# A change to a kernel

A Trainium2 kernel in raw Bass. Each change is traced through the code before it is run; then its result is given, and at the end why.

## The inputs

From the reference program:

~~~python
D_MODEL = 1024
BATCH = 1
SEQ = 1024
DEPTH = 2
DEC_BATCH = 8
DEC_SEQ = 4
PAST_LEN = 2048
PAGE_SIZE = 128
D_MIX = D_MODEL
D_A = D_MIX // 2
HEAD_A = 64
N_HEADS_A = D_A // HEAD_A
LORA_W = 64
LORA_A = 64
LORA_G = 128
D_A_PROJ = 3 * D_A + LORA_W + LORA_A + LORA_G
SPLITS_A = (D_A, 2 * D_A, 3 * D_A, 3 * D_A + LORA_W, 3 * D_A + LORA_W + LORA_A)
D_B = D_MIX - D_A
S5_GROUP = 16
N_GROUPS_B = D_B // S5_GROUP
S5_STATE = 64
D_IN_AB = D_A_PROJ + D_B
HEAD_C = 128
HALF_C = HEAD_C // 2
N_HEADS_C = D_MIX // HEAD_C
SCALE_C = HALF_C ** -0.5
Q_BLOCK = 128
D_FF = 4 * D_MODEL
RMS_EPS = 1e-6
GN_EPS = 64e-5
DECAY_SCALE = math.exp(-0.5)
LAMBDA_INIT = 0.8 - 0.6 * math.exp(-0.3 * 1)
NEG_INF = -1e30
F32 = jnp.float32
kernel_name = 'hybrid_rwkv7_s5_diffattn_decoder_step'
~~~

The reference program's inputs, by name, type and shape:

~~~text
x_prompt: float32 [1, 1024, 1024]
x_sample: float32 [8, 4, 1024]
state_shift: float32 [8, 1792]
state_wkv: float32 [8, 8, 64, 64]
state_ssm_re: float32 [8, 32, 64]
state_ssm_im: float32 [8, 32, 64]
cache_k: float32 [160, 128, 8, 128]
cache_v: float32 [160, 128, 8, 128]
page_table: int32 [8, 16]
c_prompt: float32 [1, 1024]
c_sample: float32 [8, 1024]
norm_mix: float32 [2, 1024]
norm_mlp: float32 [2, 1024]
norm_f: float32 [1024]
w_ada: float32 [2, 1024, 6144]
b_ada: float32 [2, 6144]
w_out: float32 [2, 1024, 1024]
w_up: float32 [2, 1024, 4096]
w_down: float32 [2, 4096, 1024]
w_in_ab: float32 [1024, 2304]
rwkv_mu: float32 [1792]
rwkv_w0: float32 [512]
rwkv_w_up: float32 [64, 512]
rwkv_a0: float32 [512]
rwkv_a_up: float32 [64, 512]
rwkv_g_up: float32 [128, 512]
rwkv_k_k: float32 [512]
rwkv_k_a: float32 [512]
rwkv_r_k: float32 [8, 64]
rwkv_lnx_w: float32 [512]
rwkv_lnx_b: float32 [512]
s5_lam_re: float32 [32, 64]
s5_lam_im: float32 [32, 64]
s5_log_dt: float32 [32]
s5_b_re: float32 [32, 64, 16]
s5_b_im: float32 [32, 64, 16]
s5_c_re: float32 [32, 16, 64]
s5_c_im: float32 [32, 16, 64]
s5_d: float32 [32, 16]
s5_w_glu: float32 [512, 512]
s5_b_glu: float32 [512]
diff_w_qkv: float32 [1024, 3072]
diff_lq1: float32 [64]
diff_lk1: float32 [64]
diff_lq2: float32 [64]
diff_lk2: float32 [64]
diff_subln: float32 [128]
~~~

## The kernel

This version passes the check below. Parts that the changes do not touch are left out, as marked.

~~~python
import math
from contextlib import ExitStack
import numpy as np
import concourse.bass as bass
from concourse import mybir
F32 = mybir.dt.float32
I32 = mybir.dt.int32
ALU = mybir.AluOpType
ACT = mybir.ActivationFunctionType
AX = mybir.AxisListType
P = 128
D = 1024
KT = D // P
TP, NB, TS = 1024, 8, 4
NS = NB * TS
T = TP + NS
CH = T // 3
CHUNKS = [(i * CH, (i + 1) * CH) for i in range(3)]
TILES = [(i * P, P) for i in range(TP // P)] + [(TP, NS)]
N_PAIR = 4
ZT = 14
C64 = 64
N_G, G_CH, S_ST = 32, 16, 64
L8 = 8
NC8 = TP // L8
H_C, PAGE, N_PAGES, N_POOL = 8, 128, 16, 160
EPS, GN_EPS = 1e-6, 64e-5
DECAY = math.exp(-0.5)
LAM0 = 0.8 - 0.6 * math.exp(-0.3)
NEG = -1e30
TWO_PI_HI = 6.28125
TWO_PI_LO = 2 * math.pi - TWO_PI_HI
ROUND = 1.5 * 2.0 ** 23
PI_IN = 3.1415925
VEC = {}
for _name, _rows in (("norm_mix", 16), ("norm_mlp", 16), ("norm_f", 8), ("rwkv_mu", 14), ("rwkv_w0", 4),
                     ("rwkv_a0", 4), ("rwkv_k_k", 4), ("rwkv_k_a", 4), ("rwkv_r_k", 4), ("rwkv_lnx_w", 4),
                     ("rwkv_lnx_b", 4), ("s5_b_glu", 4), ("diff_subln", 1)):
    VEC[_name] = (sum(n for _, n in VEC.values()), _rows)
N_VEC = sum(n for _, n in VEC.values())
SH_M, SC_M, G_M, SH_F, SC_F, G_F = range(0, 48, 8)
AT_ADA, AT_IN = 0, 48
AT_PAIRS = AT_IN + 1
AT_U = AT_PAIRS + 2 * N_PAIR
AT_GLU = AT_U + 2
AT_OUT = [AT_GLU + 1, None]
AT_MLP = [AT_OUT[0] + 4, None]
AT_QKV = AT_MLP[0] + 32
AT_OUT[1] = AT_QKV + 12
AT_MLP[1] = AT_OUT[1] + 4
N_ITEMS = AT_MLP[1] + 32
def weight_stream(w):
    def dense(src, k0, c0, n):
        return [[(src[k0:k0 + 1024, :], c0 + i * 256, 256)] for i in range(n)]
    def mlp(layer):
        return [x for q in range(4)
                for x in dense(w["w_up"][layer], 0, q * 1024, 4) + dense(w["w_down"][layer], q * 1024, 0, 4)]
    w_in = w["w_in_ab"]
    items = dense(w["w_ada"][0], 0, 0, 24) + dense(w["w_ada"][1], 0, 0, 24) + dense(w_in, 0, 1536, 1)
    for j in range(N_PAIR):
        items.append([(w_in, j * P, P), (w_in, 512 + j * P, P)])
        items.append([(w_in, 1024 + j * P, P)])
    items += dense(w_in, 0, 1792, 2) + [[(w["s5_w_glu"], 0, 512)]]
    items += dense(w["w_out"][0], 0, 0, 4) + mlp(0)
    items += dense(w["diff_w_qkv"], 0, 0, 12)
    items += dense(w["w_out"][1], 0, 0, 4) + mlp(1)
    assert len(items) == N_ITEMS
    return items
KIND = {step: kind for kind, steps in {
    "start": "step masks consts cond_sig silu vecs_turned cond_turned condT lam_dots lam_exps xin_turned xin_copied "
             "mod_sums mod_biased zb_zero",
    "norm": "squares squares_used std h_ready",
    "tile": "set_done set_free relu x_mid x_part x_ready hidden mixed weights_used zb_ready zb_used",
    "mix_in": "lora_ready sg_ready lw_sig a_ready g_ready kk_sq rk_prod lx e_lx e_l e_nl kk_norm gn_std s0_turned s0_copied "
              "sfin_turned sout_ready gn_sq mix_ready",
    "chunk": "tm_turned tm_ready grams gram_masked d2 d2_copied d4 d4_copied d8 d8_copied f4p f_level level_p1 "
             "level_copied level_p2 akkv m_ready rhs_ready xy xy_copied zq zq_copied tt tt_ready rw_free o_sample "
# ... lines 78 to 86 left out
    "rows": "y_row_turned y_row_copied",
}.items() for step in steps.split()}
class Ledger:
    def __init__(self, nc, ctx, known):
        self.nc, self.ctx, self.known = nc, ctx, known
        self.sems, self.count, self.at = {}, {}, {}
    def sem(self, name):
        if name not in self.sems:
            self.sems[name] = self.ctx.enter_context(self.nc.semaphore(name))
        return self.sems[name]
    def sig(self, engine, *steps, by=1):
        name = f"{engine}_{KIND.get(steps[0][0], steps[0][0])}"
        self.count[name] = self.count.get(name, 0) + by
        for step in steps:
            self.at[step] = (name, self.count[name])
        return self.sem(name), by
    def when(self, *step):
        if self.known is None:
            return self.sem("first_build"), 1
        name, value = self.known[step]
        return self.sem(name), value
    def own(self, engine, step):
        name = f"{engine}_{KIND.get(step[0], step[0])}"
        return self.sem(name), self.count[name]
class Region:
    def __init__(self, buf, size):
        self.buf, self.size, self.at = buf, size, 0
    def take(self, *shape, parts=P):
        n = int(np.prod(shape))
        assert self.at + n <= self.size, (self.at, n, self.size)
        ap = self.buf[0:parts, self.at:self.at + n]
        self.at += n
        if len(shape) == 1:
            return ap
        names = " ".join(f"d{i}" for i in range(len(shape)))
        return ap.rearrange(f"p ({names}) -> p {names}", **{f"d{i}": s for i, s in enumerate(shape)})
def mid(ap, n):
    return ap.unsqueeze(1).to_broadcast([ap.shape[0], n, ap.shape[1]])
def rep(ap, n):
    return ap.unsqueeze(len(ap.shape)).to_broadcast(list(ap.shape) + [n])
def smp(ap):
    return ap[:, TP:T].rearrange("p (b q) -> p b q", q=TS)
# ... lines 129 to 132 left out
GROUPS = [(g, [(2 * g * P, P), (2 * g * P + P, P)], P) for g in range(4)] + [(4, [(TP, NS)], NS)]
class Memory:
    def __init__(self, nc, ctx):
        def sb(name, shape, dt=F32):
            return ctx.enter_context(nc.sbuf_tensor(name, shape, dt))
        def tiles(buf):
            return buf[:, 0:KT * T].rearrange("p (k t) -> p k t", t=T)
        self.xbuf, self.hbuf, self.mbuf = (sb(n, [P, KT * T]) for n in ("xbuf", "hbuf", "mbuf"))
        self.xT, self.hT, self.mT = tiles(self.xbuf), tiles(self.hbuf), tiles(self.mbuf)
        self.ring = sb("ring", [P, 4, 2048])
        WORK = 15900
# ... lines 144 to 146 left out
        self.msk4 = sb("msk4", [NS, 4, NS])
        self.vecT = sb("vecT", [P, P])
        self.bT = sb("bT", [P, 96])
        self.modT = sb("modT", [P, 2, 48, 9])
        self.gain = sb("gain", [P, 2, 2, KT, 9])
        self.condT = sb("condT", [P, KT, 9])
        self.shiftT = sb("shiftT", [P, ZT, NB])
        self.lastz = sb("lastz", [P, ZT, 9])
        self.lam = sb("lam", [P, 8])
        self.eps = sb("eps", [P, 2])
        self.banks = ctx.enter_context(nc.psum_tensor("banks", [P, 8, 512], F32))
        self.spill = nc.dram_tensor("x_spill", (P, KT * T), F32, kind="Internal").ap()
        h = self.hbuf
        self.vrows = h[:, 7100:7228]
        self.brows, self.crows, self.csig = h[0:96, 0:P], h[0:9, 1024:2048], h[0:9, 6000:7024]
        self.srows = h[0:8, 2048:2048 + ZT * P]
        self.lrows = h[0:1, 4096:4352]
        self.sq = work[:, 0:2 * T].rearrange("p (i t) -> p i t", i=2)
        self.rstd = work[:, 2 * T:3 * T]
        r = Region(work, WORK)
        self.zb = r.take(1025 + 40)
        chunkwise = Region(work[:, 8:8 + 1024], 1024)
        self.XY, self.ZTt, self.QTt = chunkwise.take(2, 2, 2, C64), chunkwise.take(2, P), chunkwise.take(2, P)
        self.lora, self.sgd = r.take(T), r.take(T)
# ... lines 171 to 177 left out
        self.SOUT = r.take(9, C64)
        r = Region(self.xbuf, KT * T)
        self.LW, self.Lc, self.T1, self.KH, self.BH, self.rowm = (r.take(T) for _ in range(6))
        self.QO = self.LW
# ... lines 182 to 184 left out
        self.RHS = r.take(2, 2, 2, C64)
        r = Region(self.mbuf[:, 4 * T:8 * T], 4 * T)
        self.TM = r.take(2, 4, P)
        self.Dd, self.Dt, self.FF, self.FT = (r.take(4, P) for _ in range(4))
# ... lines 189 to 241 left out
    def mask(self, i, n=P):
        return self.msk4[:, i, :] if n == NS else self.msk[:, i, :]
    def vec(self, name, i=0):
        r = VEC[name][0] + i
        return self.vecT[:, r:r + 1]
    def slot(self, n):
        return self.ring[:, n % 4, :]
    def wblock(self, n, width=256, at=0):
        return self.slot(n)[:, at:at + 8 * width].rearrange("p (k m) -> p k m", k=8)
    def page(self, n):
        return self.ring[:, (n % 8) // 2, (n % 2) * 1024:(n % 2) * 1024 + 1024]
def decoder_step(nc, a, o, known):
    with ExitStack() as ctx:
        led = Ledger(nc, ctx, known)
        m = Memory(nc, ctx)
        block = ctx.enter_context(nc.Block())
        sync_program(nc, block, led, m, a, o)
        gpsimd_program(nc, block, led, m, a, o)
        tensor_program(nc, block, led, m)
        vector_program(nc, block, led, m)
        scalar_program(nc, block, led, m)
        return led.at
def sync_program(nc, block, led, m, a, o):
    sig, when = led.sig, led.when
    @block.sync
    def _(sp):
        def load(dst, src, step):
            sp.dma_start(dst, src).then_inc(*sig("dma", step, by=16))
        for name, (r, n) in VEC.items():
            src = a[name]
# ... lines 272 to 284 left out
        stream = weight_stream(a)
        def weights(first, last):
            for n in range(first, last):
                if n >= 4:
                    sp.wait_ge(*when("weights_used", n - 4))
                if n == AT_OUT[1]:
                    sp.wait_ge(*when("pages_done"))
                at = 0
                for src, c0, cols in stream[n]:
                    kt = src.shape[0] // P
                    dst = m.slot(n)[:, at:at + kt * cols].rearrange("p (k c) -> p k c", k=kt)
                    sp.dma_start(dst, src[:, c0:c0 + cols].rearrange("(k p) c -> p k c", p=P)) \
                      .then_inc(*sig(f"slot{n % 4}", ("weights_in", n), by=16))
                    at += kt * cols
        for i, (t0, n) in enumerate(TILES):
# ... lines 300 to 312 left out
        for b in range(NB):
            for kind, cache in enumerate(("cache_k", "cache_v")):
                for p in range(N_PAGES):
                    n = (b * 2 + kind) * N_PAGES + p
                    if n < 8:
                        sp.wait_ge(*when("weights_used", AT_OUT[1] - 4 + n // 2))
                    else:
                        sp.wait_ge(*when("page_used", n - 8))
# ... lines 321 to 327 left out
def gpsimd_program(nc, block, led, m, a, o):
    sig, when = led.sig, led.when
    @block.gpsimd
    def _(pool):
        def do(ins, *steps):
            steps = steps or (("step",),)
            ins.then_inc(*sig("pool", *steps))
            pool.wait_ge(*led.own("pool", steps[0]))
        def sel(ap, op, base, pattern, cm, fill=0.0):
            do(nc.gpsimd.affine_select(out=ap, in_=ap, compare_op=op, fill=fill, base=base,
                                       pattern=pattern, channel_multiplier=cm))
        def dma(dst, src, step):
            pool.dma_start(dst, src).then_inc(*sig("pooldma", step, by=16))
        do(nc.gpsimd.memset(m.ident[:, :], 0.0))
        sel(m.ident[:, :], ALU.not_equal, 0, [[-1, P]], 1, fill=1.0)
# ... lines 343 to 347 left out
        def block_diagonal(ap, n):
            blocks = ap.shape[1] // n
            v = ap.rearrange("p (b c) -> p b c", c=n)
            sel(v, ALU.is_ge, 0, [[-n, blocks], [0, n]], 1)
            sel(v, ALU.is_ge, n - 1, [[n, blocks], [0, n]], -1)
# ... lines 353 to 371 left out
        for j in range(N_PAIR):
# ... lines 373 to 379 left out
            dma(o["s_wkv"][:, 2 * j:2 * j + 2].rearrange("b h v k -> (h v) b k"), m.SOUT[:, 1:9, :], ("sout_out", j))
        pool.wait_ge(*when("mix_ready", N_PAIR - 1))
        pool.wait_ge(*when("sout_out", N_PAIR - 1))
        do(nc.gpsimd.memset(m.UsA, 0.0), ("usa_zero",))
        for h in range(2):
# ... lines 385 to 420 left out
            def rows(t):
                return t[0, t0:t0 + n].rearrange("t h d -> t (h d)")
            def srows(t):
                return t.rearrange("b q h d -> (b q) (h d)")
# ... lines 425 to 441 left out
def tensor_program(nc, block, led, m):
    sig, when = led.sig, led.when
    banks = m.banks
    @block.tensor
    def _(pe):
        def mm(out, lhsT, rhs, start=True, stop=True):
            return nc.tensor.matmul(out, lhsT, rhs, start=start, stop=stop)
        def tr(out, in_):
            k = in_.shape[0]
            return nc.tensor.transpose(out, in_, m.ident[0:k, 0:k])
        n_tile = [0]
        def ptile(lhs, rhs, kts=KT, used=None):
            n = n_tile[0]
            n_tile[0] += 1
            if n >= 2:
                pe.wait_ge(*when("set_free", n - 2))
            for k in range(kts):
                for c, (t0, t1) in enumerate(CHUNKS):
                    last = mm(banks[:, 3 * (n % 2) + c, 0:CH], lhs(k), rhs(k)[:, t0:t1], k == 0, k == kts - 1)
            last.then_inc(*sig("pe", ("set_done", n), *([("weights_used", used)] if used is not None else [])))
        def dense_tiles(n0, items, src):
            for n in range(n0, n0 + items):
                pe.wait_ge(*when("weights_in", n))
                for half in range(2):
                    w = m.wblock(n)[:, :, half * P:half * P + P]
                    ptile(lambda k: w[:, k, :], lambda k: src[:, k, :], used=n if half else None)
# ... lines 468 to 474 left out
        pe.wait_ge(*when("silu"))
        for k in range(KT):
            last = tr(banks[:, 1, k * 9:k * 9 + 9], m.crows[:, k * P:k * P + P])
        last.then_inc(*sig("pe", ("cond_turned",)))
        for i, (t0, n) in enumerate(TILES):
            pe.wait_ge(*when("xin", i))
            for half in range(2):
                if i:
                    pe.wait_ge(*when("xin_copied", i - 1, half))
                for q in range(4):
                    k = half * 4 + q
                    last = tr(banks[:, 6 + half, q * P:q * P + n], m.yrow[0:n, i % 2, k * P:k * P + P])
                last.then_inc(*sig("pe", ("xin_turned", i, half)))
        pe.wait_ge(*when("condT"))
        pe.wait_ge(*when("lam_exps"))
        mm(banks[:, 4, 0:2], m.mean1[0:1, :], m.lam[0:1, 2:4])
        for n in range(AT_ADA, AT_IN):
            pe.wait_ge(*when("weights_in", n))
            if n >= 2:
                pe.wait_ge(*when("mod_biased", n - 2))
            for half in range(2):
                for k in range(KT):
                    last = mm(banks[:, n % 2, half * 16:half * 16 + 9], m.wblock(n)[:, k, half * P:half * P + P],
                              m.condT[:, k, :], k == 0, k == KT - 1)
            last.then_inc(*sig("pe", ("mod_sums", n), ("weights_used", n)))
        pe.wait_ge(*when("mod_biased", AT_IN - 1))
        def norm_sums(tag):
            for k in range(KT):
                pe.wait_ge(*when("squares", tag, k))
                for c, (t0, t1) in enumerate(CHUNKS):
                    last = mm(banks[:, c, 0:CH], m.mean1[:, :], m.sq[:, k % 2, t0:t1], k == 0, k == KT - 1)
                last.then_inc(*sig("pe", ("squares_used", tag, k)))
        def free_banks():
            for n in (n_tile[0] - 2, n_tile[0] - 1):
                if n >= 0:
                    pe.wait_ge(*when("set_free", n))
        norm_sums((0, 0))
        pe.wait_ge(*when("h_ready", 0, 0))
        dense_tiles(AT_IN, 1, m.hT)
        for j in range(N_PAIR):
            rk, vv = AT_PAIRS + 2 * j, AT_PAIRS + 2 * j + 1
            pe.wait_ge(*when("weights_in", rk))
            ptile(lambda k: m.wblock(rk, P)[:, k, :], lambda k: m.hT[:, k, :])
            ptile(lambda k: m.wblock(rk, P, 1024)[:, k, :], lambda k: m.hT[:, k, :], used=rk)
            pe.wait_ge(*when("weights_in", vv))
            ptile(lambda k: m.wblock(vv, P)[:, k, :], lambda k: m.hT[:, k, :], used=vv)
            js = slice(j * P, j * P + P)
            pe.wait_ge(*when("lora_ready"))
            ptile(lambda k: m.lorw[0:64, 0, js], lambda k: m.lora[0:64, :], kts=1)
            ptile(lambda k: m.lorw[64:128, 0, js], lambda k: m.lora[64:128, :], kts=1)
            pe.wait_ge(*when("sg_ready"))
            ptile(lambda k: m.lorw[:, 1, js], lambda k: m.sgd, kts=1)
            pe.wait_ge(*when("kk_sq", j))
            ptile(lambda k: m.bd1[:, :], lambda k: m.T1, kts=1)
            pe.wait_ge(*when("rk_prod", j))
            ptile(lambda k: m.bd1[:, :], lambda k: m.T1, kts=1)
            pe.wait_ge(*when("s0_in", j))
            for b in range(NB):
                last = tr(banks[:, 6 + b // 4, (b % 4) * P:(b % 4) * P + P], m.S0in[:, b, :])
            last.then_inc(*sig("pe", ("s0_turned", j)))
            pe.wait_ge(*when("s0_copied", j))
            free_banks()
            for g, tl, n in GROUPS:
# ... lines 538 to 553 left out
        for half in range(2):
            n = AT_U + half
            pe.wait_ge(*when("weights_in", n))
            for q in range(12):
                i = half * 12 + q
# ... lines 559 to 564 left out
                for k in range(KT):
                    last = mm(out, m.hT[:, k, cols], m.wblock(n)[:, k, :], k == 0, k == KT - 1)
                last.then_inc(*sig("pe", ("u_done", i), *([("weights_used", n)] if q == 11 else [])))
        pe.wait_ge(*when("s5_in"))
        pe.wait_ge(*when("d_rows"))
# ... lines 570 to 583 left out
        for part in range(3):
            pe.wait_ge(*when("y_copied", 3, part))
        pe.wait_ge(*when("weights_in", AT_GLU))
        for ft in range(4):
            w = m.slot(AT_GLU).rearrange("p (k c) -> p k c", k=4)
            ptile(lambda k: w[:, k, ft * P:ft * P + P], lambda k: m.yT[:, k, :], kts=4,
                  used=AT_GLU if ft == 3 else None)
        def out_and_mlp(layer):
            pe.wait_ge(*when("mixed", layer))
            dense_tiles(AT_OUT[layer], 4, m.mT)
            free_banks()
            norm_sums((layer, 1))
            pe.wait_ge(*when("h_ready", layer, 1))
            for q in range(4):
                dense_tiles(AT_MLP[layer] + 8 * q, 4, m.hT)
                pe.wait_ge(*when("hidden", layer, q))
                dense_tiles(AT_MLP[layer] + 8 * q + 4, 4, m.mT)
            free_banks()
# ... lines 602 to 605 left out
        for n in range(AT_QKV + 8, AT_QKV + 12):
            pe.wait_ge(*when("weights_in", n))
            for i, (t0, cnt) in enumerate(TILES):
                e = (n - AT_QKV - 8) * 9 + i
                if e >= 2:
                    pe.wait_ge(*when("v_copied", e - 2))
                for k in range(KT):
                    last = mm(banks[0:cnt, 6 + e % 2, 0:256], m.hT[:, k, t0:t0 + cnt], m.wblock(n)[:, k, :],
                              k == 0, k == KT - 1)
                last.then_inc(*sig("pe", ("v_done", e), *([("weights_used", n)] if i == 8 else [])))
        free_banks()
        for i, (t0, cnt) in enumerate(TILES):
# ... lines 618 to 623 left out
        for half in range(2):
# ... lines 625 to 673 left out
    sig, when = led.sig, led.when
    banks = m.banks
# ... lines 676 to 678 left out
    def cell(bank, i, rows=n, cols=n):
        return banks[0:rows, bank, i * P:i * P + cols]
# ... lines 681 to 690 left out
            def two(bank):
                return banks[0:n, bank, t * 256:t * 256 + 256].rearrange("p (i t) -> p i t", i=2)[:, :, 0:n]
# ... lines 693 to 700 left out
        last = mm(cell(1, i), Dd[0:n, i, 0:n], Dt[0:n, i, 0:n])
# ... lines 702 to 704 left out
        last = mm(cell(7, i), PW[0:n, 0, i, 0:n], FF[0:n, i, 0:n])
# ... lines 706 to 731 left out
        last = mm(banks[0:n, 4, u * C64:u * C64 + C64], m.AKK[0:n, u, 0:n], TM[0:n, t, 2, h * C64:h * C64 + C64])
# ... lines 733 to 736 left out
        last = mm(cell(5, 2 * t + h, n, P), FF[0:n, 2 * t + h, 0:n], m.RHS[0:n, t, h, :, :])
# ... lines 738 to 740 left out
        def both_heads(bank):
            return banks[:, bank, 0:256].rearrange("p (h t) -> p h t", h=2)[:, :, 0:n]
# ... lines 743 to 745 left out
        last = mm(both_heads(2 + t), XY[0:n, t, 1, :, :], m.ARB[0:n, us, 0:n], False, True)
# ... lines 747 to 771 left out
        for half in range(2):
# ... lines 773 to 784 left out
    sig, when = led.sig, led.when
    banks = m.banks
# ... lines 787 to 794 left out
        last = tr(banks[:, gg // 2, c0 + 136:c0 + 144], m.UsA[:, g, 0:8, :].rearrange("p j n -> p (j n)"))
# ... lines 796 to 803 left out
        last = tr(banks[:, 6 + gg // 4, (gg % 4) * P:(gg % 4) * P + P], m.ABx[:, gg, :, :].rearrange("p j n -> p (j n)"))
# ... lines 805 to 807 left out
        last = tr(banks[:, 6 + gg // 4, (gg % 4) * P:(gg % 4) * P + P], m.ABy[:, gg, :, :].rearrange("p j n -> p (j n)"))
# ... lines 809 to 814 left out
        last = mm(banks[:, 4 + gg // 2, c0:c0 + 144], m.ETy[:, gg, :], m.UT[:, gg, :])
# ... lines 816 to 825 left out
        last = mm(outs, m.h0[:, 0, :, g], carry, False, True)
# ... lines 827 to 837 left out
    sig, when = led.sig, led.when
    banks = m.banks
    pe.wait_ge(*when("o_copied", 63))
    pe.wait_ge(*when("o_copied", 62))
    def turn_page(b, p):
        n = b * 2 * N_PAGES + p
        e = b * N_PAGES + p
        pe.wait_ge(*when("page_in", n))
        for half in range(2):
            if e:
                pe.wait_ge(*when("page_copied", e - 1, half))
            for q in range(4):
                h = half * 4 + q
                last = tr(banks[:, 4 + half, q * P:q * P + P], m.page(n)[:, h * P:h * P + P])
            last.then_inc(*sig("pe", ("page_turned", e, half), *([("page_used", n)] if half else [])))
# ... lines 853 to 858 left out
        def qh(h):
            return m.qpad[:, b % 2, h * 64:h * 64 + 64]
# ... lines 861 to 900 left out
def vector_program(nc, block, led, m):
    sig, when = led.sig, led.when
    banks, v = m.banks, nc.vector
    vec, mask = m.vec, m.mask
    @block.vector
    def _(ve):
        def do(ins, *steps):
            steps = steps or (("step",),)
            ins.then_inc(*sig("vector", *steps))
            ve.wait_ge(*led.own("vector", steps[0]))
        def tt(out, x, y, op, *steps):
            do(v.tensor_tensor(out, x, y, op), *steps)
        def ts(out, x, s1, o1, s2=None, o2=None, steps=()):
            do(v.tensor_scalar(out, x, s1, None, o1) if o2 is None else v.tensor_scalar(out, x, s1, s2, o1, o2), *steps)
        def stt(out, x, s, y, o1, o2, *steps):
            do(v.scalar_tensor_tensor(out=out, in0=x, scalar=s, in1=y, op0=o1, op1=o2), *steps)
        def cp(out, x, *steps):
            do(v.tensor_copy(out, x), *steps)
        def red(out, x, op, *steps):
            do(v.tensor_reduce(out, x, AX.X, op), *steps)
        n_tile = [0]
        def next_set():
            n = n_tile[0]
            n_tile[0] += 1
            return n, 3 * (n % 2)
        V_ = dict(ve=ve, do=do, tt=tt, ts=ts, stt=stt, cp=cp, red=red)
# ... lines 927 to 934 left out
        ve.wait_ge(*when("vecs_turned"))
        cp(m.vecT[:, 0:N_VEC], banks[:, 0, 0:N_VEC])
        cp(m.bT[:, :], banks[:, 0, 128:224])
        cp(m.shiftT[:, :, :], banks[:, 2, 0:ZT * NB].rearrange("p (k b) -> p k b", b=NB))
        ve.wait_ge(*when("cond_turned"))
        cp(m.condT[:, :, :], banks[:, 1, 0:72].rearrange("p (k b) -> p k b", b=9), ("condT",))
        ve.wait_ge(*when("params_in"))
        for i in range(2):
            q, k = m.lrows[:, 128 * i:128 * i + 64], m.lrows[:, 128 * i + 64:128 * i + 128]
            tt(q, q, k, ALU.mult)
            red(m.lam[0:1, i:i + 1], q, ALU.add, *([("lam_dots",)] if i else []))
        for n in range(48):
            layer, s = n // 24, (n % 24) * 2
            ve.wait_ge(*when("mod_sums", n))
            tt(m.modT[:, layer, s:s + 2, :], banks[:, n % 2, 0:32].rearrange("p (m b) -> p m b", b=16)[:, :, 0:9],
               rep(m.bT[:, layer * 48 + s:layer * 48 + s + 2], 9), ALU.add, ("mod_biased", n))
        cp(m.lam[:, 4:6], banks[:, 4, 0:2])
        tt(m.lam[:, 6:7], m.lam[:, 4:5], m.lam[:, 5:6], ALU.subtract)
        ts(m.lam[:, 6:7], m.lam[:, 6:7], -float(D), ALU.mult, -LAM0, ALU.add)
        for layer in range(2):
            for w, (sc, nm) in enumerate(((SC_M, "norm_mix"), (SC_F, "norm_mlp"))):
                r = VEC[nm][0] + 8 * layer
                g = m.gain[:, layer, w, :, :]
                ts(g, m.modT[:, layer, sc:sc + 8, :], 1.0, ALU.add)
                tt(g, g, rep(m.vecT[:, r:r + 8], 9), ALU.mult)
        def norm(layer, w):
            ve.wait_ge(*when("std", (layer, w)))
            do(v.reciprocal(m.rstd, m.rstd))
            for k in range(KT):
                h, x = m.hT[:, k, :], m.xT[:, k, :]
                last = [("h_ready", layer, w)] if k == KT - 1 else []
                if layer == 2:
                    stt(h, x, vec("norm_f", k), m.rstd, ALU.mult, ALU.mult, *last)
                    continue
                G, sh = m.gain[:, layer, w, k, :], m.modT[:, layer, (SH_M, SH_F)[w] + k, :]
                stt(h[:, 0:TP], x[:, 0:TP], G[:, 0:1], m.rstd[:, 0:TP], ALU.mult, ALU.mult)
                ts(h[:, 0:TP], h[:, 0:TP], sh[:, 0:1], ALU.add)
                tt(smp(h), smp(x), smp(m.rstd), ALU.mult)
                tt(smp(h), smp(h), rep(G[:, 1:9], TS), ALU.mult)
                tt(smp(h), smp(h), rep(sh[:, 1:9], TS), ALU.add, *last)
        norm(0, 0)
        ve.wait_ge(*when("spilled", 0))
# ... lines 977 to 980 left out
        def shifted(dst, zi, n):
            mu = vec("rwkv_mu", zi)
            z, zp = m.zb[:, 1:1 + TP], m.zb[:, 0:TP]
            s = m.zb[:, 1025:1065].rearrange("p (b q) -> p b q", q=5)
            ve.wait_ge(*when("zb_ready", n))
            tt(dst[:, 0:TP], zp, z, ALU.subtract)
            stt(dst[:, 0:TP], dst[:, 0:TP], mu, z, ALU.mult, ALU.add)
            tt(smp(dst), s[:, :, 0:4], s[:, :, 1:5], ALU.subtract)
            stt(smp(dst), smp(dst), mu, s[:, :, 1:5], ALU.mult, ALU.add, ("zb_used", n))
        shifted(m.lora, 12, next_set()[0])
        shifted(m.sgd, 13, next_set()[0])
        for j in range(N_PAIR):
# ... lines 993 to 1000 left out
            KK = KR[:, 0, :]
# ... lines 1002 to 1028 left out
            def ch(ap):
                return ap[:, 0:TP].rearrange("p (c t) -> p c t", t=C64)
# ... lines 1031 to 1060 left out
            do(v.reciprocal(T1, T1))
            tt(QO, QO, T1, ALU.mult)
            ts(QO, QO, vec("rwkv_lnx_w", j), ALU.mult, vec("rwkv_lnx_b", j), ALU.add)
            tt(QO, QO, m.BON, ALU.add)
            ve.wait_ge(*when("g_ready", j))
            tt(m.mT[:, j, :], QO, m.Gf, ALU.mult, ("mix_ready", j))
        vector_s5(nc, led, m, V_)
        for ft in range(4):
            n, s = next_set()
            ve.wait_ge(*when("glu_sig", ft))
            tt(m.mT[:, 4 + ft, :], m.yT[:, ft, :], m.sT, ALU.mult, ("glu_used", ft), *([("mixed", 0)] if ft == 3 else []))
        def residual(layer, gsec, tiles, final):
            for k in range(tiles):
                n, s = next_set()
                ve.wait_ge(*when("set_done", n))
                gate, x = m.modT[:, layer, gsec + k, :], m.xT[:, k, :]
                tail = TP - 2 * CH
                ps = banks[:, s + 2, tail:CH].rearrange("p (b q) -> p b q", q=TS)
# ... lines 1079 to 1081 left out
                tmp = m.rstd[:, 0:NS].rearrange("p (b q) -> p b q", q=TS)
                tt(tmp, ps, rep(gate[:, 1:9], TS), ALU.mult, ("set_free", n))
                tt(smp(x), smp(x), tmp, ALU.add, *([final] if k == tiles - 1 else []))
        def out_and_mlp(layer):
            ve.wait_ge(*when("x_back", layer))
            residual(layer, G_M, 8, ("x_mid", layer))
            norm(layer, 1)
            for q in range(4):
                for k in range(8):
                    n, s = next_set()
                    ve.wait_ge(*when("relu", n))
                    tt(m.mT[:, k, :], m.mT[:, k, :], m.mT[:, k, :], ALU.mult, *([("hidden", layer, q)] if k == 7 else []))
                residual(layer, G_F, 8, ("x_ready", layer + 1) if q == 3 else ("x_part", layer, q))
# ... lines 1095 to 1127 left out
def vector_rwkv_group(nc, led, m, V_, j, g, tl, n):
    when = led.when
    ve, do, tt, ts, stt, cp = (V_[x] for x in ("ve", "do", "tt", "ts", "stt", "cp"))
    banks, mask, ident = m.banks, m.mask, m.ident
# ... lines 1132 to 1137 left out
        def gram(bank, i):
            return banks[0:n, bank, 0:nt * 256].rearrange("p (t i c) -> p t i c", i=2, c=P)[:, :, i, 0:n]
# ... lines 1140 to 1148 left out
    F = FF[0:n, 0:k, 0:n]
    ts(F, Dt[0:n, 0:k, 0:n], -1.0, ALU.mult)
    tt(F, F, mid(ident[0:n, 0:n], k), ALU.add, ("gram_masked", j, g))
    def cells(bank):
        return banks[0:n, bank, 0:k * P].rearrange("p (u t) -> p u t", t=P)[:, :, 0:n]
# ... lines 1154 to 1189 left out
    TT, SBD, QO, WC = m.TT, m.SBD, m.QO, m.WC
# ... lines 1191 to 1208 left out
    for half in range(2):
# ... lines 1210 to 1222 left out
def vector_s5(nc, led, m, V_):
    when = led.when
    ve, do, tt, ts, stt, cp = (V_[x] for x in ("ve", "do", "tt", "ts", "stt", "cp"))
    banks, v = m.banks, nc.vector
    A, S, M = ALU.add, ALU.subtract, ALU.mult
# ... lines 1228 to 1253 left out
    def cmul(xr, xi, yr, yi, outr, outi, t1, t2):
        tt(t1, xr, yr, M)
        tt(t2, xi, yi, M)
        tt(t1, t1, t2, S)
        tt(t2, xr, yi, M)
        tt(outi, xi, yr, M)
        tt(outi, outi, t2, A)
        cp(outr, t1)
# ... lines 1262 to 1321 left out
        def power(xo, yo, xi, yi):
            tt(xo, xi, ar, M)
            tt(m.q1, yi, ai, M)
            tt(m.q2, xi, ai, M)
            tt(xo, xo, m.q1, S)
            tt(yo, yi, ar, M)
            tt(yo, yo, m.q2, A)
# ... lines 1329 to 1362 left out
        for half in range(2):
# ... lines 1364 to 1366 left out
        for half in range(2):
# ... lines 1368 to 1370 left out
        for half in range(4):
# ... lines 1372 to 1398 left out
    when = led.when
    ve, do, tt, ts, stt, cp, red = (V_[x] for x in ("ve", "do", "tt", "ts", "stt", "cp", "red"))
    banks, v, ident = m.banks, nc.vector, m.ident
# ... lines 1402 to 1414 left out
    nm = m.nmask[0:64, 7, :]
# ... lines 1416 to 1420 left out
    def qpad(b):
        if b >= 2:
            ve.wait_ge(*when("page_scored", (b - 2) * N_PAGES + 15))
        pad = m.qpad[:, b % 2, :].rearrange("p (h s) -> p h s", s=72)
        for c in range(2):
            cs = slice(64 * c, 64 * c + 64)
            cp(pad[cs, :, 4 * c:4 * c + 4], m.qTs[cs, :, b * 4:b * 4 + 4], *([("qpad", b)] if c else []))
# ... lines 1428 to 1464 left out
def scalar_program(nc, block, led, m):
    sig, when = led.sig, led.when
    banks, vec = m.banks, m.vec
    @block.scalar
    def _(ac):
        def do(ins, *steps):
            steps = steps or (("step",),)
            ins.then_inc(*sig("scalar", *steps))
            ac.wait_ge(*led.own("scalar", steps[0]))
        def act(out, x, f, *steps, bias=0.0, scale=1.0, accum=None):
            kw = {"accum_out": accum} if accum is not None else {}
            do(nc.scalar.activation(out, x, f, bias=bias, scale=scale, **kw), *steps)
        def cp(out, x, *steps):
            do(nc.scalar.copy(out, x), *steps)
        n_tile = [0]
        def next_set():
            n = n_tile[0]
            n_tile[0] += 1
            return n, 3 * (n % 2)
        ac.wait_ge(*when("params_in"))
        act(m.csig, m.crows, ACT.Sigmoid, ("cond_sig",))
        for i, (t0, n) in enumerate(TILES):
            for half in range(2):
                ac.wait_ge(*when("xin_turned", i, half))
                cp(m.xT[:, 4 * half:4 * half + 4, t0:t0 + n],
                   banks[:, 6 + half, :].rearrange("p (q t) -> p q t", q=4)[:, :, 0:n], ("xin_copied", i, half),
                   *([("xin_used", i)] + ([("x_ready", 0)] if i == 8 else []) if half else []))
        ac.wait_ge(*when("lam_dots"))
        act(m.lam[0:1, 2:4], m.lam[0:1, 0:2], ACT.Exp, ("lam_exps",))
        def squares(layer, w):
            for k in range(KT):
                if k >= 2:
                    ac.wait_ge(*when("squares_used", (layer, w), k - 2))
                act(m.sq[:, k % 2, :], m.xT[:, k, :], ACT.Square, ("squares", (layer, w), k))
            ac.wait_ge(*when("squares_used", (layer, w), KT - 1))
            for c, (t0, t1) in enumerate(CHUNKS):
                act(m.rstd[:, t0:t1], banks[:, c, 0:CH], ACT.Sqrt, *([("std", (layer, w))] if c == 2 else []),
                    bias=m.eps[:, 0:1])
        squares(0, 0)
        def roots(dst, step, **kw):
            n, s = next_set()
            ac.wait_ge(*when("set_done", n))
            for c, (t0, t1) in enumerate(CHUNKS):
                act(dst[:, t0:t1], banks[:, s + c, 0:CH], ACT.Sqrt, *([step, ("set_free", n)] if c == 2 else []), **kw)
        last_z = [None]
        def z_rows(zi):
            n, s = next_set()
            ac.wait_ge(*when("set_done", n))
            if last_z[0] is None:
                ac.wait_ge(*when("zb_zero"))
            else:
                ac.wait_ge(*when("zb_used", last_z[0]))
            last_z[0] = n
            sv = m.zb[:, 1025:1065].rearrange("p (b q) -> p b q", q=5)
            cp(sv[:, :, 0], m.shiftT[:, zi, :])
            cp(m.zb[:, 1:1 + CH], banks[:, s, 0:CH])
            cp(m.zb[:, 1 + CH:1 + 2 * CH], banks[:, s + 1, 0:CH])
            cp(m.zb[:, 1 + 2 * CH:1 + TP], banks[:, s + 2, 0:TP - 2 * CH])
            cp(sv[:, :, 1:5], banks[:, s + 2, TP - 2 * CH:CH].rearrange("p (b q) -> p b q", q=TS),
               ("zb_ready", n), ("set_free", n))
            cp(m.lastz[:, zi, 0:1], m.zb[:, TP:TP + 1])
            cp(m.lastz[:, zi, 1:9], sv[:, :, 4])
        z_rows(12)
        ac.wait_ge(*when("zb_used", last_z[0]))
        act(m.lora[0:64, :], m.lora[0:64, :], ACT.Tanh, ("lora_ready",))
        z_rows(13)
        ac.wait_ge(*when("zb_used", last_z[0]))
        act(m.sgd, m.sgd, ACT.Sigmoid, ("sg_ready",))
        for j in range(N_PAIR):
            for base in (0, 4, 8):
                z_rows(base + j)
            ac.wait_ge(*when(*(("mix_ready", j - 1) if j else ("spilled", 0))))
            for dst, func, bias, step in ((m.LW, ACT.Sigmoid, "rwkv_w0", "lw_sig"), (m.Af, ACT.Sigmoid, "rwkv_a0", "a_ready"),
                                          (m.Gf, None, None, "g_ready")):
                n, s = next_set()
                ac.wait_ge(*when("set_done", n))
                for c, (t0, t1) in enumerate(CHUNKS):
                    steps = [(step, j), ("set_free", n)] if c == 2 else []
                    if func is None:
                        cp(dst[:, t0:t1], banks[:, s + c, 0:CH], *steps)
                    else:
                        act(dst[:, t0:t1], banks[:, s + c, 0:CH], func, *steps, bias=vec(bias, j))
            roots(m.T1, ("kk_norm", j))
            next_set()
            ac.wait_ge(*when("lx", j))
            act(m.T1, m.T1, ACT.Exp, ("e_lx", j))
            act(m.KH, m.Lc, ACT.Exp, ("e_l", j))
            act(m.BH, m.Lc, ACT.Exp, ("e_nl", j), scale=-1.0)
            for g, tl, n in GROUPS:
                ac.wait_ge(*when("tm_turned", j, g))
                for t in range(len(tl)):
                    cp(m.TM[0:n, t, :, :], banks[0:n, t, :].rearrange("p (i f) -> p i f", i=4),
                       *([("tm_ready", j, g)] if t == len(tl) - 1 else []))
            next_set()
            roots(m.T1, ("gn_std", j), scale=1.0 / C64, bias=m.eps[:, 1:2])
        ac.wait_ge(*when("shift_turned"))
        ac.wait_ge(*when("mix_ready", 3))
# ... lines 1562 to 1697 left out
        for i, (t0, cnt) in enumerate(TILES):
            for half in range(2):
# ... lines 1700 to 1702 left out
                cp(m.yrow[0:cnt, i % 2, half * 512:half * 512 + 512], banks[0:cnt, 6 + half, :],
                   ("y_row_copied", i, half), *([("y_rows", i)] if half else []))
def scalar_sample_attention(nc, ac, led, m, act, cp):
    when = led.when
    banks = m.banks
# ... lines 1708 to 1721 left out
_OUTS = [("y_prompt", (1, 1024, 1024)), ("y_sample", (8, 4, 1024)), ("p_shift", (1, 1792)), ("p_wkv", (1, 8, 64, 64)),
# ... lines 1723 to 1725 left out
def kernel(**inputs):
# ... lines 1727 to 1729 left out
    def build(known):
        nc = bacc.Bacc("TRN2", target_bir_lowering=False, num_devices=1)
        a = {k[3:]: nc.dram_tensor(k, v.shape, mybir.dt.from_np(v.dtype), kind="ExternalInput").ap()
             for k, v in arrays.items()}
        o = {n: nc.dram_tensor(f"out_{n}", s, F32, kind="ExternalOutput").ap() for n, s in _OUTS}
        return nc, decoder_step(nc, a, o, known)
# ... lines 1736 to 1740 left out
~~~

## The check

Each version is built for the chip and then run in the instruction-level simulator with its race detector on. The run must end, and the outputs must be finite and agree with the reference within bounds. A version can fail by a data race, a semaphore race, a deadlock, NaN or inf, wrong values, a read of memory that it has not written, or a refusal by the build. The simulator fills memory that was never written with NaN and refuses most reads of bytes that still belong to an earlier tile.

## Change 1, to the kernel above

~~~diff
--- before.py
+++ after.py
@@ -39,9 +39,12 @@
     VEC[_name] = (sum(n for _, n in VEC.values()), _rows)
 N_VEC = sum(n for _, n in VEC.values())
 SH_M, SC_M, G_M, SH_F, SC_F, G_F = range(0, 48, 8)
-AT_ADA, AT_IN = 0, 48
+N_ADA, ADA_FIRST = 48, 8
+ADA_PAIR = (N_ADA - ADA_FIRST) // N_PAIR
+ADA_BATCH = (3, 3, ADA_PAIR - 6)
+AT_IN = ADA_FIRST
 AT_PAIRS = AT_IN + 1
-AT_U = AT_PAIRS + 2 * N_PAIR
+AT_U = AT_PAIRS + (2 + ADA_PAIR) * N_PAIR
 AT_GLU = AT_U + 2
 AT_OUT = [AT_GLU + 1, None]
 AT_MLP = [AT_OUT[0] + 4, None]
@@ -49,6 +52,15 @@
 AT_OUT[1] = AT_QKV + 12
 AT_MLP[1] = AT_OUT[1] + 4
 N_ITEMS = AT_MLP[1] + 32
+def at_pair(j):
+    return AT_PAIRS + (2 + ADA_PAIR) * j
+def at_ada(n):
+    return n if n < ADA_FIRST else at_pair((n - ADA_FIRST) // ADA_PAIR) + 2 + (n - ADA_FIRST) % ADA_PAIR
+def ada_batches(j):
+    n = ADA_FIRST + j * ADA_PAIR
+    for count in ADA_BATCH:
+        yield n, n + count
+        n += count
 def weight_stream(w):
     def dense(src, k0, c0, n):
         return [[(src[k0:k0 + 1024, :], c0 + i * 256, 256)] for i in range(n)]
@@ -56,10 +68,12 @@
         return [x for q in range(4)
                 for x in dense(w["w_up"][layer], 0, q * 1024, 4) + dense(w["w_down"][layer], q * 1024, 0, 4)]
     w_in = w["w_in_ab"]
-    items = dense(w["w_ada"][0], 0, 0, 24) + dense(w["w_ada"][1], 0, 0, 24) + dense(w_in, 0, 1536, 1)
+    ada = dense(w["w_ada"][0], 0, 0, 24) + dense(w["w_ada"][1], 0, 0, 24)
+    items = ada[:ADA_FIRST] + dense(w_in, 0, 1536, 1)
     for j in range(N_PAIR):
         items.append([(w_in, j * P, P), (w_in, 512 + j * P, P)])
         items.append([(w_in, 1024 + j * P, P)])
+        items += ada[ADA_FIRST + j * ADA_PAIR:ADA_FIRST + (j + 1) * ADA_PAIR]
     items += dense(w_in, 0, 1792, 2) + [[(w["s5_w_glu"], 0, 512)]]
     items += dense(w["w_out"][0], 0, 0, 4) + mlp(0)
     items += dense(w["diff_w_qkv"], 0, 0, 12)
@@ -68,7 +82,7 @@
     return items
 KIND = {step: kind for kind, steps in {
     "start": "step masks consts cond_sig silu vecs_turned cond_turned condT lam_dots lam_exps xin_turned xin_copied "
-             "mod_sums mod_biased zb_zero",
+             "mod_sums mod_copied mod_turned mod_biased zb_zero",
     "norm": "squares squares_used std h_ready",
     "tile": "set_done set_free relu x_mid x_part x_ready hidden mixed weights_used zb_ready zb_used",
     "mix_in": "lora_ready sg_ready lw_sig a_ready g_ready kk_sq rk_prod lx e_lx e_l e_nl kk_norm gn_std s0_turned s0_copied "
@@ -161,6 +175,7 @@
         self.brows, self.crows, self.csig = h[0:96, 0:P], h[0:9, 1024:2048], h[0:9, 6000:7024]
         self.srows = h[0:8, 2048:2048 + ZT * P]
         self.lrows = h[0:1, 4096:4352]
+        self.modrow = self.mbuf[0:9, 3 * T:3 * T + 256]
         self.sq = work[:, 0:2 * T].rearrange("p (i t) -> p i t", i=2)
         self.rstd = work[:, 2 * T:3 * T]
         r = Region(work, WORK)
@@ -485,19 +500,29 @@
                     k = half * 4 + q
                     last = tr(banks[:, 6 + half, q * P:q * P + n], m.yrow[0:n, i % 2, k * P:k * P + P])
                 last.then_inc(*sig("pe", ("xin_turned", i, half)))
+        def modulation(first, last):
+            for n in range(first, last + 1):
+                if n == first and n:
+                    pe.wait_ge(*when("mod_biased", n - 1))
+                elif n >= first + 2:
+                    pe.wait_ge(*when("mod_biased" if n >= first + 3 else "mod_copied", n - 3 if n >= first + 3 else n - 2))
+                if n < last:
+                    pe.wait_ge(*when("weights_in", at_ada(n)))
+                    for k in range(KT):
+                        ins = mm(banks[0:9, 6 + n % 2, 0:256], m.condT[:, k, :], m.wblock(at_ada(n))[:, k, :],
+                                 k == 0, k == KT - 1)
+                    ins.then_inc(*sig("pe", ("mod_sums", n), ("weights_used", at_ada(n))))
+                if n > first:
+                    pe.wait_ge(*when("mod_copied", n - 1))
+                    for h in range(2):
+                        ins = tr(banks[:, 6 + n % 2, 256 + h * 16:256 + h * 16 + 9], m.modrow[:, h * P:h * P + P])
+                    ins.then_inc(*sig("pe", ("mod_turned", n - 1)))
         pe.wait_ge(*when("condT"))
         pe.wait_ge(*when("lam_exps"))
         mm(banks[:, 4, 0:2], m.mean1[0:1, :], m.lam[0:1, 2:4])
-        for n in range(AT_ADA, AT_IN):
-            pe.wait_ge(*when("weights_in", n))
-            if n >= 2:
-                pe.wait_ge(*when("mod_biased", n - 2))
-            for half in range(2):
-                for k in range(KT):
-                    last = mm(banks[:, n % 2, half * 16:half * 16 + 9], m.wblock(n)[:, k, half * P:half * P + P],
-                              m.condT[:, k, :], k == 0, k == KT - 1)
-            last.then_inc(*sig("pe", ("mod_sums", n), ("weights_used", n)))
-        pe.wait_ge(*when("mod_biased", AT_IN - 1))
+        for half in range(2):
+            pe.wait_ge(*when("xin_copied", 8, half))
+        modulation(0, ADA_FIRST)
         def norm_sums(tag):
             for k in range(KT):
                 pe.wait_ge(*when("squares", tag, k))
@@ -512,7 +537,8 @@
         pe.wait_ge(*when("h_ready", 0, 0))
         dense_tiles(AT_IN, 1, m.hT)
         for j in range(N_PAIR):
-            rk, vv = AT_PAIRS + 2 * j, AT_PAIRS + 2 * j + 1
+            rk, vv = at_pair(j), at_pair(j) + 1
+            batches = ada_batches(j)
             pe.wait_ge(*when("weights_in", rk))
             ptile(lambda k: m.wblock(rk, P)[:, k, :], lambda k: m.hT[:, k, :])
             ptile(lambda k: m.wblock(rk, P, 1024)[:, k, :], lambda k: m.hT[:, k, :], used=rk)
@@ -524,10 +550,15 @@
             ptile(lambda k: m.lorw[64:128, 0, js], lambda k: m.lora[64:128, :], kts=1)
             pe.wait_ge(*when("sg_ready"))
             ptile(lambda k: m.lorw[:, 1, js], lambda k: m.sgd, kts=1)
+            modulation(*next(batches))
             pe.wait_ge(*when("kk_sq", j))
             ptile(lambda k: m.bd1[:, :], lambda k: m.T1, kts=1)
+            modulation(*next(batches))
             pe.wait_ge(*when("rk_prod", j))
             ptile(lambda k: m.bd1[:, :], lambda k: m.T1, kts=1)
+            last_mod = next(batches)
+            modulation(*last_mod)
+            pe.wait_ge(*when("mod_biased", last_mod[1] - 1))
             pe.wait_ge(*when("s0_in", j))
             for b in range(NB):
                 last = tr(banks[:, 6 + b // 4, (b % 4) * P:(b % 4) * P + P], m.S0in[:, b, :])
@@ -943,20 +974,16 @@
             q, k = m.lrows[:, 128 * i:128 * i + 64], m.lrows[:, 128 * i + 64:128 * i + 128]
             tt(q, q, k, ALU.mult)
             red(m.lam[0:1, i:i + 1], q, ALU.add, *([("lam_dots",)] if i else []))
-        for n in range(48):
-            layer, s = n // 24, (n % 24) * 2
-            ve.wait_ge(*when("mod_sums", n))
-            tt(m.modT[:, layer, s:s + 2, :], banks[:, n % 2, 0:32].rearrange("p (m b) -> p m b", b=16)[:, :, 0:9],
-               rep(m.bT[:, layer * 48 + s:layer * 48 + s + 2], 9), ALU.add, ("mod_biased", n))
         cp(m.lam[:, 4:6], banks[:, 4, 0:2])
         tt(m.lam[:, 6:7], m.lam[:, 4:5], m.lam[:, 5:6], ALU.subtract)
         ts(m.lam[:, 6:7], m.lam[:, 6:7], -float(D), ALU.mult, -LAM0, ALU.add)
-        for layer in range(2):
-            for w, (sc, nm) in enumerate(((SC_M, "norm_mix"), (SC_F, "norm_mlp"))):
-                r = VEC[nm][0] + 8 * layer
-                g = m.gain[:, layer, w, :, :]
-                ts(g, m.modT[:, layer, sc:sc + 8, :], 1.0, ALU.add)
-                tt(g, g, rep(m.vecT[:, r:r + 8], 9), ALU.mult)
+        def gains(layer, w):
+            sc, r = (SC_M, SC_F)[w], VEC[("norm_mix", "norm_mlp")[w]][0] + 8 * layer
+            g = m.gain[:, layer, w, :, :]
+            ts(g, m.modT[:, layer, sc:sc + 8, :], 1.0, ALU.add)
+            tt(g, g, rep(m.vecT[:, r:r + 8], 9), ALU.mult)
+        ve.wait_ge(*when("mod_biased", ADA_FIRST - 1))
+        gains(0, 0)
         def norm(layer, w):
             ve.wait_ge(*when("std", (layer, w)))
             do(v.reciprocal(m.rstd, m.rstd))
@@ -1064,6 +1091,10 @@
             tt(QO, QO, m.BON, ALU.add)
             ve.wait_ge(*when("g_ready", j))
             tt(m.mT[:, j, :], QO, m.Gf, ALU.mult, ("mix_ready", j))
+        ve.wait_ge(*when("mod_biased", N_ADA - 1))
+        gains(0, 1)
+        gains(1, 0)
+        gains(1, 1)
         vector_s5(nc, led, m, V_)
         for ft in range(4):
             n, s = next_set()
@@ -1491,6 +1522,20 @@
                    *([("xin_used", i)] + ([("x_ready", 0)] if i == 8 else []) if half else []))
         ac.wait_ge(*when("lam_dots"))
         act(m.lam[0:1, 2:4], m.lam[0:1, 0:2], ACT.Exp, ("lam_exps",))
+        def modulation(first, last):
+            for n in range(first, last + 1):
+                if n < last:
+                    ac.wait_ge(*when("mod_sums", n))
+                    if n > first:
+                        ac.wait_ge(*when("mod_turned", n - 1))
+                    cp(m.modrow, banks[0:9, 6 + n % 2, 0:256], ("mod_copied", n))
+                if n > first:
+                    ac.wait_ge(*when("mod_turned", n - 1))
+                    layer, s = (n - 1) // 24, ((n - 1) % 24) * 2
+                    for h in range(2):
+                        act(m.modT[:, layer, s + h, :], banks[:, 6 + n % 2, 256 + h * 16:256 + h * 16 + 9], ACT.Identity,
+                            *([("mod_biased", n - 1)] if h else []), bias=m.bT[:, layer * 48 + s + h:layer * 48 + s + h + 1])
+        modulation(0, ADA_FIRST)
         def squares(layer, w):
             for k in range(KT):
                 if k >= 2:
@@ -1531,6 +1576,7 @@
         ac.wait_ge(*when("zb_used", last_z[0]))
         act(m.sgd, m.sgd, ACT.Sigmoid, ("sg_ready",))
         for j in range(N_PAIR):
+            batches = ada_batches(j)
             for base in (0, 4, 8):
                 z_rows(base + j)
             ac.wait_ge(*when(*(("mix_ready", j - 1) if j else ("spilled", 0))))
@@ -1544,12 +1590,16 @@
                         cp(dst[:, t0:t1], banks[:, s + c, 0:CH], *steps)
                     else:
                         act(dst[:, t0:t1], banks[:, s + c, 0:CH], func, *steps, bias=vec(bias, j))
+                if step == "g_ready":
+                    modulation(*next(batches))
             roots(m.T1, ("kk_norm", j))
+            modulation(*next(batches))
             next_set()
             ac.wait_ge(*when("lx", j))
             act(m.T1, m.T1, ACT.Exp, ("e_lx", j))
             act(m.KH, m.Lc, ACT.Exp, ("e_l", j))
             act(m.BH, m.Lc, ACT.Exp, ("e_nl", j), scale=-1.0)
+            modulation(*next(batches))
             for g, tl, n in GROUPS:
                 ac.wait_ge(*when("tm_turned", j, g))
                 for t in range(len(tl)):
~~~

### Trace

**Step 1. The hunks.**
- Constants: `AT_ADA` goes; `N_ADA=48`, `ADA_FIRST=8`, `ADA_PAIR=10`, `ADA_BATCH=(3,3,4)`, `AT_IN=8`; new `AT_U`.
- `at_pair`, `at_ada`, `ada_batches`: stream indices.
- `weight_stream`: 8 ada items first, then 10 after each pair's two items.
- `KIND`: `mod_copied`, `mod_turned` join "start".
- `Memory`: `modrow`, 9 partitions × 256 at column 3T of `mbuf`.
- PE: `modulation` with banks 6 and 7; the old loop on banks 0 and 1 goes; waits on `xin_copied` 8.
- PE pair loop: three batches and a wait on the last `mod_biased`.
- Vector: the loop of 48 `mod_sums` waits goes; `gains` is split into (0,0) early and three late calls.
- Scalar: `modulation` copies rows, then biases into `modT`; called once early and three times per pair.

**Step 2. Stream indices.** `AT_PAIRS=9`, and `AT_U=9+12*4=57`; before it was 49+8=57, so everything later keeps its slot. For n=8, `at_ada` gives 9+2=11; for n=17, 20; for n=18, `at_pair(1)+2=23`; for n=47, 45+2+9=56. The list has 8 items, then item 8 for `AT_IN`, then 9 and 10 for pair 0, then 11 to 20. PE consumes them in this order: the rk item, the vv item, then batches 8..10, 11..13, 14..17. Each item signals `weights_used`. The `n-4` wait on the ring is met in order. The callers of `weights` are left out, so whether one names `AT_ADA` cannot be told.

**Step 3. Can the double use of banks 6 and 7 collide?** Take first=0. At n=0 PE writes sums to bank 6. At n=1 it writes bank 7, waits `mod_copied` 0, then transposes item 0 into bank 7, columns 256 on. Scalar waits `mod_sums` 1 and `mod_turned` 0 before it reads bank 7. At n=2 PE waits `mod_copied` 0 before bank 6 is rewritten, and bank 6 held no transposes. At n=3 it waits `mod_biased` 0, which scalar signals after `mod_copied` 1, so both reads of bank 7 have ended. At n=8 there are no sums; the wait is `mod_biased` 5, which follows the copy of item 6 from bank 6, and item 7 is transposed into bank 6. The Trainium skill's PSUM page guards by bank and quadrant, and these waits do so. Both sides use `6 + n % 2`, so the indices match.

**Step 4. The single row buffer.** `cp(m.modrow, ...)` for n waits `mod_turned` n-1, so PE has finished reading the previous row. For a new batch, scalar's last biases already followed `mod_turned` of the earlier item. PE reads after `mod_copied`. The tile `mT[:, 3, :]` shares the bytes, but vector writes it at the end of pair 3, downstream of group results. PE issues those groups only after `mod_biased` 47. Whether `yrow` lies there is left out.

**Step 5. Who used banks 6 and 7 before a batch?** Before n=0 PE waits `xin_copied` 8 for both halves. Before batch 1 of pair j+1, the g tile waits `set_free` of the w tile. Scalar signals that after waiting `mix_ready` j, and vector's bank reads of pair j precede that. Before the `S0in` transposes PE waits the batch's last `mod_biased`. The banks are free each time.

**Step 6. Shapes and operands.** The sums use `condT[:, k, :]` [128,9] as stationary and [128,256] as moving: an output of [9,256]. The transpose takes [9,128] to [128,9]. The columns are 0..255, 256..264 and 272..280 of 512. Scalar reads PSUM and writes SBUF in fp32, with a [128,1] bias from `bT`. `bT` was copied before `condT` was signalled, and PE waits for `condT` before any sum. These are legal.

**Step 7. Can the pair loop lock?** Scalar runs g, batch 1, kk roots, batch 2, the wait on `lx`, the exps, batch 3. PE runs the g tile, batch 1, kk tile, batch 2, rk tile, batch 3. `lx` would need the rk tile, issued before batch 3. If vector needed the turned `S0in` before it signals `lx`, there would be a cycle; that order is in lines left out, and the printed lines show none.

**Step 8. The removed vector block and its waits.** The old loop ran `ve.wait_ge(*when("mod_sums", n))` for 48 items before `cp(m.lam[:, 4:6], banks[:, 4, 0:2])`. PE issues `mm(banks[:, 4, 0:2], ...)` before `mod_sums` 0, and by the TensorE page of the Trainium skill matmuls complete in program order. So that wait also covered the lambda matmul. What covers it now? Vector runs `red(...)` with `lam_dots`, waits only for its own increment, then runs the `cp` from bank 4. The new `ve.wait_ge(*when("mod_biased", ADA_FIRST - 1))` stands after the `cp` and two more operations, so it is too late.

**Step 9. Following the order there.** The matmul needs `lam_exps`; scalar makes that after `lam_dots`, which is vector's red just before the `cp`. The chain red → Exp → matmul holds, yet nothing links matmul → `cp` or `cp` → matmul. The matmul has no signal of its own. Vector goes on at once, while PE must still see the Exp finish. The `cp` therefore normally reads bank 4 before anything printed has written it, which would give NaN in `lam`. The matmul write and vector read touch the same bytes and the same bank × quadrant, unordered.

**Step 10. The remaining places.** `gains(0, 0)` needs sections 8..15; items 0..7 give two each, sections 0..15, all in by `mod_biased` 7. The late gains wait `mod_biased` 47, before `residual` and `norm(0, 1)`. Increments on `scalar_start` and `pe_start` each come from one in-order engine, and no stray increment appears.

**Step 11. Weighing.** The bank scheme, ring and row buffer hold. The lambda copy lost its only wait on PE, on every schedule. The forecast is a data race on PSUM bank 4 between the lambda matmul and vector's copy. The same fault may show instead as NaN or as an unwritten read, since the copy likely runs first. A possible lock over hidden lines ranks below.

Verdict before the run: it fails with a data race (chance of passing: 4 in 100).

### Result

The version read memory that it had not written, or went out of bounds.

~~~text
RuntimeError: Attempt to read data for psum tensor banks (id: 1) accessed memory that's uninitialized
~~~

## Trying a fix

Steps 8 and 9 found this fault: the unwritten `banks` read fits `cp(m.lam[:, 4:6], banks[:, 4, 0:2])`, though the message names no line. Moving the `mod_biased` wait above it supplies the missing order after the lambda matmul and adds no wait.

~~~diff
--- before.py
+++ after.py
@@ -975,4 +975,5 @@
             tt(q, q, k, ALU.mult)
             red(m.lam[0:1, i:i + 1], q, ALU.add, *([("lam_dots",)] if i else []))
+        ve.wait_ge(*when("mod_biased", ADA_FIRST - 1))
         cp(m.lam[:, 4:6], banks[:, 4, 0:2])
         tt(m.lam[:, 6:7], m.lam[:, 4:5], m.lam[:, 5:6], ALU.subtract)
@@ -983,5 +984,4 @@
             ts(g, m.modT[:, layer, sc:sc + 8, :], 1.0, ALU.add)
             tt(g, g, rep(m.vecT[:, r:r + 8], 9), ALU.mult)
-        ve.wait_ge(*when("mod_biased", ADA_FIRST - 1))
         gains(0, 0)
         def norm(layer, w):
~~~

`mod_biased` 7 follows `mod_sums` 7 through the scalar engine, and PE issues those sums after the lambda matmul, so bank 4 is written before the copy. PE reuses bank 4 only after `h_ready`, which vector signals later. No cycle arises: scalar and PE need nothing from vector during items 0 to 7 beyond `condT` and `lam_dots`, both signalled earlier. The remaining risk is a fault in the pair batches or in left-out lines that the early stop hid. Chance of passing: 84 in 100.

The patched version passed the check.

The run confirms that the copy needed order behind PE's lambda matmul; the patched version was not run on a chip. The patch cures the fault and keeps the whole change. `mod_sums` 0 would already be enough for the copy, so `mod_biased` 7 gives up the overlap of the copy and the two operations after it with items 1 to 7. The forecast's fear of a fault hidden in the pair batches did not come true.

## Why change 1 failed

The deciding rule is that engines are ordered only by semaphores, from the Trainium skill's architecture page. Before the change, vector's 48 waits on `mod_sums` stood ahead of the lambda copy and protected it, although they were written for the modulation sums.

A chip could be harmed too: with no order behind the matmul, the copy could take whatever the bank held into `m.lam`, which scales the attention difference (likely use; not run).

The trace in hindsight. The cause was found in steps 8 and 9; the class chosen in step 11 was wrong. Step 11 put "a data race on PSUM bank 4" first and left the unwritten read as something that "may show instead". Yet step 9 had already written that vector "goes on at once, while PE must still see the Exp finish". Vector's next instruction after `lam_dots` is the copy, and no printed line writes bank 4 earlier, so the read meets unwritten bytes before the matmul exists as a partner for a race report. What was assumed is that the race detector would speak before the check on unwritten memory. Step 9 is also wrong that the copy "would give NaN in `lam`": the simulator refused the read, so no value reached `lam`.

The bank, row-buffer and index counts of steps 2 to 6 recount correctly. The possible lock in step 7 is not a fault: the patched version keeps that loop and passes.

To carry over. When waits are removed, moved later or moved to another engine, list every later access on the old engine that those waits also covered. If such a read can now run ahead of a longer chain through other engines that makes its data, and nothing wrote its bytes before, forecast an unwritten read rather than a reported race.
